# A change to a kernel

A Trainium2 kernel in raw Bass. Each change is traced through the code before it is run; then its result is given, and at the end why.

## The inputs

From the reference program:

~~~python
D_MODEL = 1024
BATCH = 1
SEQ = 128
DEPTH = 2
DEC_BATCH = 1
DEC_SEQ = 512
PAST_LEN = 128
GRID_W = 64
N_EVEN = (DEPTH + 1) // 2
N_ODD = DEPTH // 2
NA_HEADS = 8
NA_HEAD_DIM = 64
NA_ROWS = 8
NA_COLS = 16
MLA_HEADS = 8
MLA_Q_RANK = 384
MLA_KV_RANK = 256
MLA_NOPE_DIM = 64
MLA_ROPE_DIM = 32
MLA_V_DIM = 64
RET_HEADS = 4
RET_DK = D_MODEL // RET_HEADS
RET_DV = 2 * D_MODEL // RET_HEADS
RET_CHUNK = 128
FFN_DIM = ((8 * D_MODEL // 3 + 127) // 128) * 128
N_MOD = 9
Q_BLOCK = 128
ROPE_BASE = 10000.0
EPS = 1e-6
NA_WIDTH = NA_HEADS * NA_HEAD_DIM
MLA_OUT = MLA_HEADS * MLA_V_DIM
EVEN_IN = 3 * NA_WIDTH + MLA_Q_RANK + MLA_KV_RANK + MLA_ROPE_DIM
RET_IN = 2 * RET_HEADS * RET_DK + 3 * RET_HEADS * RET_DV
kernel_name = 'hybrid_diffusion_na_mla_retention_step'
_drawn_inputs = setup_inputs
def setup_inputs(seed: int = 0) -> dict:
    key = jax.random.key(seed)
    ks = iter(jax.random.split(key, 32))
    f32 = jnp.float32
    D = D_MODEL
    def nrm(shape, scale):
        return jax.random.normal(next(ks), shape, f32) * scale
    base_decay = jnp.log(1.0 - 2.0 ** (-5.0 - jnp.arange(RET_HEADS, dtype=f32)))
    return {
        'x_prompt': nrm((BATCH, SEQ, D), 1.0),
        'x_sample': nrm((DEC_BATCH, DEC_SEQ, D), 1.0),
        'c': nrm((DEC_BATCH, D), 1.0),
        'cache_na_k': nrm((DEC_BATCH, N_EVEN, PAST_LEN, NA_HEADS, NA_HEAD_DIM), 1.0),
        'cache_na_v': nrm((DEC_BATCH, N_EVEN, PAST_LEN, NA_HEADS, NA_HEAD_DIM), 1.0),
        'cache_mla_ckv': nrm((DEC_BATCH, N_EVEN, PAST_LEN, MLA_KV_RANK), 1.0),
        'cache_mla_krope': nrm((DEC_BATCH, N_EVEN, PAST_LEN, MLA_ROPE_DIM), 1.0),
        'state_ret': nrm((DEC_BATCH, N_ODD, 2, RET_HEADS, RET_DK, RET_DV), 0.5),
        'c_ctx': nrm((D,), 1.0),
        'norm_g': 1.0 + nrm((DEPTH, 3, D), 0.05),
        'ada_w': nrm((DEPTH, D, N_MOD * D), 0.5 * D ** -0.5),
        'ada_b': nrm((DEPTH, N_MOD * D), 0.02),
        'ffn_w13': nrm((DEPTH, 2, D, 2 * FFN_DIM), D ** -0.5),
        'ffn_w2': nrm((DEPTH, 2, FFN_DIM, D), FFN_DIM ** -0.5),
        'mix_w_in': nrm((N_EVEN, D, EVEN_IN), D ** -0.5),
        'mla_q_norm': 1.0 + nrm((N_EVEN, MLA_Q_RANK), 0.05),
        'mla_kv_norm': 1.0 + nrm((N_EVEN, MLA_KV_RANK), 0.05),
        'mla_w_uq': nrm((N_EVEN, MLA_Q_RANK, MLA_HEADS * (MLA_NOPE_DIM + MLA_ROPE_DIM)), MLA_Q_RANK ** -0.5),
        'mla_w_ukv': nrm((N_EVEN, MLA_KV_RANK, MLA_HEADS * (MLA_NOPE_DIM + MLA_V_DIM)), MLA_KV_RANK ** -0.5),
        'na_rpb': nrm((N_EVEN, NA_HEADS, 2 * NA_ROWS - 1, 2 * NA_COLS - 1), 0.05),
        'mix_w_out': nrm((N_EVEN, NA_WIDTH + MLA_OUT, D), (NA_WIDTH + MLA_OUT) ** -0.5),
        'ret_w_in': nrm((N_ODD, D, RET_IN), D ** -0.5),
        'ret_log_decay': base_decay[None, None, :] * (1.0 + nrm((N_ODD, 2, RET_HEADS), 0.1)),
        'ret_w_out': nrm((N_ODD, RET_HEADS * RET_DV, D), (RET_HEADS * RET_DV) ** -0.5),
        'final_norm_g': 1.0 + nrm((D,), 0.05),
    }
def setup_inputs(seed=0):
    import zlib
    import numpy as np
    out = dict(_drawn_inputs(seed))
    spreads = {}
    factors = {'cache_na_k': 3.336,
     'cache_mla_ckv': 6.46,
     'cache_mla_krope': 8.0,
     'mla_q_norm': 8.0,
     'na_rpb': 64.0}
    for name, (base, spread) in spreads.items():
        noise = np.random.default_rng([zlib.crc32(name.encode()), seed]).standard_normal(out[name].shape)
        drawn = base * np.exp(spread * noise) if base else spread * noise
        out[name] = __import__('jax').numpy.asarray(drawn.astype(out[name].dtype))
    for name, factor in factors.items():
        out[name] = (out[name] * factor).astype(out[name].dtype)
    return out
~~~

## The kernel

This version passes the check below. Parts that the changes do not touch are left out, as marked.

~~~python
import math
from contextlib import ExitStack
import numpy as np
import concourse.bass as bass
from concourse import mybir
D = 1024
P = 128
KD = D // P
NCTX, NLAT, PAST = 128, 512, 128
T = NCTX + NLAT
HT = T // 2
NT = T // P
GRID_W = 64
ROWS = NLAT // GRID_W
NAH, NAD, NA_ROWS, NA_COLS = 8, 64, 8, 16
MLH, QR, KVR, NOPE, ROPE, VD = 8, 384, 256, 64, 32, 64
RH, DK, DV = 4, 256, 512
# ... lines 18 to 22 left out
RING = 4
# ... lines 24 to 28 left out
ADA_RING = 4
# ... lines 30 to 47 left out
def lat_of(ap):
    return ap[:, NCTX:T]
def build(nc, a):
# ... lines 51 to 53 left out
    with ctx:
        base = -(-nc.sbuf_base // 32) * 32
        cursor = [base]
        def place(name, cols, dt=fp32, at=None):
            off = cursor[0] if at is None else at
            t = nc.alloc_sbuf_tensor_at(name, [P, cols], dt, offset=off)
            if at is None:
                cursor[0] += -(-cols // 8) * 32
            return t[:, :]
# ... lines 63 to 66 left out
        x = place("x", KD * T).rearrange("p (k t) -> p k t", k=KD)
        h_at = cursor[0]
        h2f = place("h2", KD * 2 * T, f32r)
# ... lines 70 to 74 left out
        rope_mla = place("rope_mla", NLAT)
        rope_tmp = place("rope_tmp", NLAT)
# ... lines 77 to 102 left out
        g2f = place("g2", KD * 2 * T, f32r)
        g2 = g2f.rearrange("p (k s t) -> p k s t", k=KD, s=2)
        e_at = g_at + 4 * 2 * T * 4
        f_at = g_at + 8 * 2 * T * 4
        tmp_s = place("tmp_s", 2 * T, at=f_at).rearrange("p (a t) -> p a t", a=2)
        tmp_g = place("tmp_g", 2 * T, at=f_at + 2 * T * 4).rearrange("p (a t) -> p a t", a=2)
        tmp_q = place("tmp_q", 2 * T, at=f_at + 4 * T * 4).rearrange("p (a t) -> p a t", a=2)
        end = nc.sbuf_usable_end // 32 * 32
        ada_at = end - (ADA_RING * BW + 2 * BW) * 4
        ada = place("ada", ADA_RING * BW, at=ada_at).rearrange("p (r c) -> p r c", r=ADA_RING)
        acc = place("acc", 2 * BW, at=ada_at + ADA_RING * BW * 4).rearrange("p (s c) -> p s c", s=2)
        el = [e_at]
        def over(name, cols, limit):
            t = place(name, cols, at=el[0])
# ... lines 117 to 119 left out
        qa = over("qa", 4 * T, ada_at).rearrange("p (k t) -> p k t", k=4)
        ka = over("ka", 4 * (PAST + T), ada_at).rearrange("p (k t) -> p k t", k=4)
        stage = el[0]
        cqr = over("cqr", 3 * T, ada_at).rearrange("p (k t) -> p k t", k=3)
        ckvr = over("ckvr", 2 * (PAST + T), ada_at).rearrange("p (k t) -> p k t", k=2)
        esq = over("esq", 2 * T, ada_at).rearrange("p (a t) -> p a t", a=2)
        el[0] = stage
        sb01 = over("sb01", 2 * T, ada_at).rearrange("p (a t) -> p a t", a=2)
        sb2 = place("sb2", T, at=diag_at)
        sbs = [sb01[:, 0, :], sb01[:, 1, :], sb2]
        pt = over("pt", 5 * NLAT, ada_at).rearrange("p (k q) -> p k q", k=5)
        bias = over("bias", 2 * 14 * GRID_W, ada_at).rearrange("p (a c) -> p a c", a=2)
        qb = place("qb", 4 * T, at=e_at).rearrange("p (k t) -> p k t", k=4)
        kb = place("kb", 4 * (PAST + T), at=e_at + 4 * T * 4).rearrange("p (k t) -> p k t", k=4)
        yx = place("yx", 2 * T, at=e_at).rearrange("p (a t) -> p a t", a=2)
# ... lines 135 to 140 stand in the diff
        rg = over("rg", 2 * NT * DV, end).rearrange("p (s t c) -> p s t c", s=2, t=NT)
        rq = over("rq", 2 * T, end).rearrange("p (k t) -> p k t", k=2)
        rk_at = el[0]
        rk = over("rk", 2 * T, end).rearrange("p (k t) -> p k t", k=2)
        rqd = place("rqd", 4 * 2 * P, at=rk_at).rearrange("p (a k c) -> p a k c", a=4, k=2)
# ... lines 146 to 153 left out
        ps = ctx.enter_context(nc.psum_tensor("ps", [P, 8, 512], fp32))
# ... lines 155 to 161 left out
        def sem(name):
            names[name] = ctx.enter_context(nc.semaphore(name))
            return names[name]
        wt_load = [sem(f"wt_load{i}") for i in range(RING)]
        wt_hi, wt_lo = sem("wt_hi"), sem("wt_lo")
        wt_free = sem("wt_free")
        const_ld, x_ld = sem("const_ld"), sem("x_ld")
        sc_done = sem("sc_done")
        ada_load = [sem(f"ada_load{i}") for i in range(ADA_RING)]
        ada_op, ada_mm, ada_ev = sem("ada_op"), sem("ada_mm"), sem("ada_ev")
        ada_rowc = sem("ada_rowc")
        silu_done = sem("silu_done")
        up_free = sem("up_free")
# ... lines 175 to 181 stand in the diff
        pool_step = sem("pool_step")
        em_ev, em_kr, v_ev = sem("em_ev"), sem("em_kr"), sem("v_ev")
        em_ld, em_ld2, em_ld3, em_ld4 = sem("em_ld"), sem("em_ld2"), sem("em_ld3"), sem("em_ld4")
        esq_done, est_mm = sem("esq_done"), sem("est_mm")
        e_var, e_pow, e_diag, e_rb = sem("e_var"), sem("e_pow"), sem("e_diag"), sem("e_rb")
        c_n, c_hi, c_lo = sem("c_n"), sem("c_hi"), sem("c_lo")
        s_mm, s_neg, s_exp, s_p = sem("s_mm"), sem("s_neg"), sem("s_exp"), sem("s_p")
        t_mm, t_ev, pv_mm = sem("t_mm"), sem("t_ev"), sem("pv_mm")
        o_hi, o_lo = sem("o_hi"), sem("o_lo")
        rp_rep = sem("rp_rep")
        bias_ld = [sem("bias_ld0"), sem("bias_ld1")]
        bias_rdy = sem("bias_rdy")
        kb_rope, q_rope, mq_ev, mk_ev = sem("kb_rope"), sem("q_rope"), sem("mq_ev"), sem("mk_ev")
        vb_ev = sem("vb_ev")
        out_done = sem("out_done")
        r_ld, r_lg, r_tab, r_tabm = sem("r_ld"), sem("r_lg"), sem("r_tab"), sem("r_tabm")
        r_rope, r_ev, r_kt, r_ktev = sem("r_rope"), sem("r_ev"), sem("r_kt"), sem("r_ktev")
        r_at, r_atev, r_qd = sem("r_at"), sem("r_atev"), sem("r_qd")
        r_umm, r_omm, r_supd, r_s0 = sem("r_umm"), sem("r_omm"), sem("r_supd"), sem("r_s0")
        r_bn, r_rs, r_on, r_gt = sem("r_bn"), sem("r_rs"), sem("r_on"), sem("r_gt")
        r_sx, r_sxout, r_y, r_yt = sem("r_sx"), sem("r_sxout"), sem("r_y"), sem("r_yt")
        y_rdy = sem("y_rdy")
# ... lines 204 to 206 left out
        UNITS = [(h, b) for h in range(NAH) for b in (1, 2, 3, 4, 0)]
        NU = len(UNITS)
# ... lines 209 to 214 left out
        def _(sp):
# ... lines 216 to 236 left out
            for k in range(KD):
                sp.wait_ge(y_rdy, k + 1)
                sp.dma_start(a["yT"][:, k, :], tmp_q[:, k, :] if k < 2 else tmp_s[:, k - 2, :] if k < 4
# ... lines 240 to 243 left out
        def _(pool):
            def ada_rows(b, slot, free):
                pool.wait_ge(ada_op, free) if free is not None else None
                pool.dma_start(ada[:, slot, :], a["ada"][b] if isinstance(b, int)
                               else a["ada"][bass.ds(b, 1)].rearrange("o p c -> (o p) c")).then_inc(ada_load[slot], 16)
            def ada_until(b0, b1):
                for b in range(b0, b1):
                    ada_rows(b, b % ADA_RING, 2 * (b - ADA_RING) + 2 if b >= ADA_RING else None)
            def ada_loop(b0, b1):
                n, rest = divmod(b1 - b0, ADA_RING)
                if n:
                    with pool.Fori(0, n) as i:
                        for u in range(ADA_RING):
                            ada_rows(i * ADA_RING + (b0 + u), (b0 + u) % ADA_RING,
# ... lines 258 to 263 stand in the diff
            pool.dma_start(a["rp_rep"].rearrange("r (e w) -> r e w", w=RPW),
                           a["rpb"].rearrange("r (o w) -> r o w", o=1).to_broadcast([NAH * RPR, RP_REP, RPW])
                           ).then_inc(rp_rep, 16)
            ada_until(0, 16 + ADA_RING)
            norm_pow(0)
            ada_loop(16 + ADA_RING, 8 * 8 + ADA_RING)
            norm_pow(1)
            pool.wait_ge(e_var, 1)
            pool.tensor_tensor(nrs[:, 0:2 * NT], nvar[:, 0:2 * NT], mhalf[:, 0:2 * NT], ALU.pow).then_inc(e_pow, 1)
            pool.wait_ge(rp_rep, 16)
            pool.wait_ge(c_lo, 5)
            pool.wait_ge(est_mm, 5)
            pool.wait_ge(c_hi, 6)
            steps = 0
            for h in range(NAH):
                if h >= 2:
                    pool.wait_ge(s_neg, 5 * (h - 2) + 4)
# ... lines 281 to 287 left out
                pool.tensor_tensor(b3, b3, colmask.rearrange("p (o n) -> p o n", o=1).to_broadcast([P, 14, GRID_W]),
                                   ALU.add).then_inc(bias_rdy, 1)
            norm_pow(2)
            ada_loop(8 * 8 + ADA_RING, 14 * 8 + ADA_RING)
            norm_pow(3)
            ada_loop(14 * 8 + ADA_RING, ADA_VECS * 8)
# ... lines 294 to 343 left out
        def _(act):
            def split(n, slot):
# ... lines 346 to 349 left out
                act.activation(w2[:, slot, 0, :], raw[:, slot, :], ACT.Copy).then_inc(wt_hi, 1)
            def split_in(i, b, off):
                slot = (b + off) % RING
                act.wait_ge(wt_load[slot], i * 16 + 16 * ((b + off) // RING + 1))
                act.wait_ge(wt_free, i * RING + (b + off + 1))
# ... lines 355 to 363 stand in the diff
                    if 8 * nn + k >= 2:
                        act.wait_ge(h_lo, 8 * nn + k - 1)
                    for part, st in ((ctx_of, 0), (lat_of, 1)):
                        ins = act.activation(part(tmp_g[:, k % 2, :]), part(tmp_s[:, k % 2, :]), ACT.Identity,
                                             bias=mod[:, NMOD * l + 3 * s, k, st:st + 1], scale=amul[:, k, st:st + 1])
                    ins.then_inc(n_h, 1)
                    act.wait_ge(n_h, 8 * nn + k + 1)
                    act.activation(h2[:, k, 0, :], tmp_g[:, k % 2, :], ACT.Copy).then_inc(h_hi, 1)
            def ffn(q):
                b0 = FFN_AT[q]
                for r, nf in enumerate(ROUNDS):
                    rb = b0 + 24 * r
                    f0 = FT * q + 8 * r
                    with act.Fori(0, nf // 2) as i:
                        for u in range(2):
# ... lines 379 to 383 left out
                            act.activation(g2[:, bass.ds(i * 2 + u, 1), 0, :].rearrange("p o t -> p (o t)"),
                                           tmp_g[:, u, :], ACT.Copy).then_inc(g_hi, 1)
# ... lines 386 to 400 left out
            for j in range(2):
                act.wait_ge(ada_op, 16 * (j + 1))
                act.activation(acc[0:2, j, :], bank2(j)[0:2, :], ACT.Copy).then_inc(ada_rowc, 1)
            norm_hi(0, 0, 0)
# ... lines 405 to 411 stand in the diff
            for e in range(13):
                split(n0 + e + LEAD, (n0 + e + LEAD) % RING)
                act.wait_ge(wt_free, done(n0 + e))
                dst = (qa[:, e, :] if e < 4 else ka[:, e - 4, PAST:] if e < 8 else cqr[:, e - 8, :] if e < 11
                       else ckvr[:, e - 11, PAST:])
                act.activation(dst, pair(e % 4), ACT.Copy).then_inc(em_ev, 1)
            for j in range(5):
                if j < 4:
                    split(n0 + 13 + j + LEAD, (n0 + 13 + j + LEAD) % RING)
                if j >= 2:
                    act.wait_ge(est_mm, j - 1)
                else:
                    act.wait_ge(em_ev, 13)
                src = cqr[:, j, :] if j < 3 else ckvr[:, j - 3, PAST:]
                act.activation(esq[:, j % 2, :], src, ACT.Square).then_inc(esq_done, 1)
            split(n0 + 17 + LEAD, (n0 + 17 + LEAD) % RING)
            act.wait_ge(wt_free, done(n0 + 17))
            act.dma_start(va[:, 4, :], a["cache_v"]).then_inc(em_ld3, 16)
            for t in range(NT):
                act.activation(va[:, 5 if t == 0 else t - 1, :], ps[:, (4 + t) % 8, :], ACT.Copy).then_inc(v_ev, 1)
            act.wait_ge(em_ev, 13)
            act.wait_ge(v_ev, NT)
            for e in range(4):
                act.dma_start(a["new_k"][:, e], ctx_of(ka[:, e, PAST:])).then_inc(out_done, 16)
            act.dma_start(a["new_v"], va[:, 5, :]).then_inc(out_done, 16)
# ... lines 437 to 439 left out
            for j in range(3):
                act.wait_ge(c_n, j + 1)
                act.activation(cq2[:, j, 0, :], cqr[:, j, :], ACT.Copy).then_inc(c_hi, 1)
            for j in range(2):
                act.wait_ge(c_n, 4 + j)
                act.activation(ckv2[:, j, 0, :], ckvr[:, j, :], ACT.Copy).then_inc(c_hi, 1)
            for j in range(2):
                act.dma_start(a["new_ckv"][:, j], ctx_of(ckvr[:, j, PAST:])).then_inc(em_ld4, 16)
            act.wait_ge(em_ld4, 32)
            act.activation(negmax[:, 3:4], mhalf[:, 0:1], ACT.Copy).then_inc(c_hi, 1)
            def exp_unit(g, na):
                h, b = UNITS[g % NU]
                act.wait_ge(s_neg, g + 1)
                nk = P if b == 0 else T
                if na and b:
                    act.activation(sbs[g % 3], sbs[g % 3], ACT.Exp, bias=negmax[:, g % 3:g % 3 + 1],
                                   accum_out=rsum[:, g % 3:g % 3 + 1]).then_inc(s_exp, 1)
                else:
                    if g >= 3:
                        act.wait_ge(t_mm, g - 2)
                    act.activation(sbs[g % 3][:, 0:nk], bank2(g % 2)[:, 0:nk], ACT.Exp,
                                   bias=negmax[:, g % 3:g % 3 + 1],
                                   scale=NAD ** -0.5 if na else (NOPE + ROPE) ** -0.5,
                                   accum_out=rsum[:, g % 3:g % 3 + 1]).then_inc(s_exp, 1)
# ... lines 464 to 478 stand in the diff
                act.activation(ctx_of(g2[:, p, 0, :]), ps[:, 7, 0:P], ACT.Copy
                               ).then_inc(o_hi, 1)
            for g in range(NU):
                exp_unit(g, True)
# ... lines 483 to 486 left out
            pt_evac(NU - 1)
# ... lines 488 to 490 left out
            for s in range(4):
                act.dma_start(kb[64:96, s, 0:PAST], a["cache_kr"]).then_inc(em_ld4, 16)
# ... lines 493 to 495 left out
            for t in range(6):
                act.activation(va[:, t, :], ps[:, t, :], ACT.Copy).then_inc(vb_ev, 1)
            for p in range(4):
# ... lines 499 to 502 left out
                for hh in range(2):
                    act.activation(qb[0:NOPE, s0 + hh, :], pair(hh)[0:NOPE], ACT.Copy).then_inc(mq_ev, 1)
                for hh in range(2):
                    act.activation(kb[0:NOPE, s0 + hh, :],
                                   pair(2, (PAST + T) // 2)[NOPE * hh:NOPE * hh + NOPE], ACT.Copy).then_inc(mk_ev, 1)
                for g in range(NU + 10 * p, NU + 10 * p + 10):
                    exp_unit(g, False)
                    if g > NU + 10 * p:
                        pt_evac(g - 1)
                pt_evac(NU + 10 * p + 9)
# ... lines 513 to 519 left out
            for m in (6, 7):
                norm_sq(m, 2, EM_X + 8 + m + 1)
            norm_hi(2, 0, 2)
            ffn(1)
            norm_hi(3, 1, 0)
# ... lines 525 to 531 stand in the diff
            act.dma_start(lgd, a["decay"].rearrange("(o c) -> o c", o=1).to_broadcast([P, 8])).then_inc(r_ld, 16)
            for hd in range(RH):
                n0r = RET_AT + RET_HEAD_BLOCKS * hd
                split(n0r + LEAD, (n0r + LEAD) % RING)
                split(n0r + 1 + LEAD, (n0r + 1 + LEAD) % RING)
# ... lines 537 to 552 left out
                for t in range(NT):
                    act.activation(rv[:, t, :], ps[:, t, :], ACT.Copy).then_inc(r_ev, 1)
                act.wait_ge(r_tab, 4 * hd + 4)
                for t in range(NT):
                    act.wait_ge(r_kt, NT * hd + t + 1)
                    for s in range(2):
                        c = s * RH + hd
                        ins = act.activation(rkt[:, s, t, :], ps[:, 5 + t % 3, 0:DK], ACT.Copy,
# ... lines 561 to 578 left out
                for j in range(4):
                    act.wait_ge(r_yt, 4 * hd + j + 1)
                    act.activation(lat_of(g2[:, j, 0, :]), ps[:, 2 * j, :], ACT.Copy)
                    act.activation(ctx_of(g2[:, j, 0, :]), ps[:, 2 * j + 1, 0:P],
                                   ACT.Copy).then_inc(o_hi, 1)
# ... lines 584 to 594 left out
        def _(dve):
# ... lines 596 to 607 left out
            def ada_rows(j, k0, k1):
                for k in range(k0, k1):
                    slot = k % ADA_RING
                    dve.wait_ge(ada_load[slot], j * 32 + 16 * (k // ADA_RING + 1))
                    for s in range(2):
                        if k:
                            dve.wait_ge(ada_op, j * 16 + (2 * k + s - 1))
                            dve.scalar_tensor_tensor(acc[:, s, :], ada[:, slot, :], sc[:, k, s:s + 1], acc[:, s, :],
                                                     ALU.mult, ALU.add).then_inc(ada_op, 1)
# ... lines 617 to 620 left out
            def ada_out(j, bank, col):
                dve.wait_ge(ada_mm, j + 1)
                src = ps[:, bank, col:col + 16].rearrange("p (m s) -> p m s", s=2)
# ... lines 624 to 628 left out
                dve.tensor_tensor(dst, src, b.to_broadcast([P, KD, 2]), ALU.add).then_inc(ada_ev, 1)
            def rstd_diag(count, nn_done, var_sem, pow_sem, diag_sem, first):
                dve.wait_ge(pow_sem, nn_done)
                dve.tensor_tensor(diag, ident.rearrange("p (o c) -> p o c", o=1).to_broadcast([P, NT, P]),
                                  nrs[:, first:first + NT].rearrange("p (t o) -> p t o", o=1).to_broadcast([P, NT, P]),
                                  ALU.mult).then_inc(diag_sem, 1)
            def norm(nn, l, s):
                dve.wait_ge(ada_ev, NMOD * l + 3 * s + 2)
# ... lines 637 to 643 stand in the diff
                for k in range(KD + 1):
                    if k < KD:
                        if 8 * nn + k >= 2:
                            dve.wait_ge(n_h, 8 * nn + k - 1)
                        dve.tensor_tensor(tmp_s[:, k % 2, :], x[:, k, :], pair(2), ALU.mult).then_inc(n_u, 1)
                    if k >= 1:
                        dve.wait_ge(h_hi, 8 * nn + k)
                        dve.tensor_tensor(h2[:, k - 1, 1, :], tmp_g[:, (k - 1) % 2, :],
                                          h2[:, k - 1, 0, :].bitcast(fp32), ALU.subtract).then_inc(h_lo, 1)
            def add_to_x(m, pr, g, count):
                if count > 8:
                    dve.wait_ge(x_upd, count - 8)
                for part, st in ((ctx_of, 0), (lat_of, 1)):
                    ins = dve.scalar_tensor_tensor(part(x[:, m, :]), part(pair(pr)),
                                                   g[:, m, st:st + 1], part(x[:, m, :]), ALU.mult, ALU.add)
                ins.then_inc(x_upd, 1)
            def ffn(q, l, s):
                b0 = FFN_AT[q]
                for r, nf in enumerate(ROUNDS):
# ... lines 663 to 665 left out
                    step = 2 if jl is None else 4
                    with dve.Fori(0, nf // step) as i:
                        for u in range(step):
# ... lines 669 to 674 left out
                            if jl is not None and u == 3:
# ... lines 676 to 681 left out
                            at = bass.ds(tiles(u), 1)
                            dve.tensor_tensor(g2[:, at, 1, :].rearrange("p o t -> p (o t)"), tmp_g[:, u % 2, :],
                                              g2[:, at, 0, :].rearrange("p o t -> p (o t)").bitcast(fp32),
                                              ALU.subtract).then_inc(g_lo, 1)
                            if jl is not None and u < 3:
# ... lines 687 to 690 left out
                    for m in range(KD):
# ... lines 692 to 695 left out
                        if jd is not None and m < KD - 1:
                            ada_rows(jd, m + 1 if m else 0, m + 2)
                    if jd is not None:
# ... lines 699 to 718 left out
            link(dve.tensor_tensor(rope_mla[0:32, :], rope_mla[0:32, :], rope_tmp[0:32, :], ALU.add))
# ... lines 720 to 723 left out
            dve.wait_ge(est_mm, 5)
            dve.tensor_scalar(nvar[:, 0:NT], ps[:, 2, 0:NT], 1.0 / QR, EPS, ALU.mult, ALU.add)
            dve.tensor_scalar(nvar[:, NT:2 * NT], ps[:, 2, 8:8 + NT], 1.0 / KVR, EPS, ALU.mult, ALU.add
# ... lines 727 to 734 left out
            for j in range(2):
                dve.scalar_tensor_tensor(ckvr[:, j, PAST:], ckvr[:, j, PAST:], gq[:, 3 + j:4 + j],
# ... lines 737 to 745 left out
            def scores(g, na):
                h, b = UNITS[g % NU]
# ... lines 748 to 750 left out
                if na and b:
# ... lines 752 to 754 left out
                    at = (6 - 2 * (b - 1)) * GRID_W
                    dve.scalar_tensor_tensor(sbs[g % 3][:, 0:NLAT], src[:, 0:NLAT], NAD ** -0.5,
                                             bias[:, h % 2, at:at + NLAT], ALU.mult, ALU.add)
                    link(dve.tensor_scalar(sbs[g % 3][:, NLAT:T], src[:, NLAT:T], NAD ** -0.5, None, ALU.mult))
                    dve.tensor_reduce(nm, sbs[g % 3], AX.X, ALU.max, negate=True).then_inc(s_neg, 1)
                else:
                    nk = P if b == 0 else T
                    link(dve.tensor_reduce(nm, src[:, 0:nk], AX.X, ALU.max, negate=True))
                    dve.tensor_scalar(nm, nm, NAD ** -0.5 if na else (NOPE + ROPE) ** -0.5, None, ALU.mult
                                      ).then_inc(s_neg, 1)
            def normalise(g):
                h, b = UNITS[g % NU]
                nk = P if b == 0 else T
                dve.wait_ge(s_exp, g + 1)
# ... lines 769 to 772 left out
            def o_part(p, base):
                dve.wait_ge(o_hi, base + p + 1)
                dve.tensor_tensor(lat_of(g2[:, p, 1, :]), ps[:, 6, :],
                                  lat_of(g2[:, p, 0, :]).bitcast(fp32), ALU.subtract)
                dve.tensor_tensor(ctx_of(g2[:, p, 1, :]), ps[:, 7, 0:P],
                                  ctx_of(g2[:, p, 0, :]).bitcast(fp32), ALU.subtract).then_inc(o_lo, 1)
            scores(0, True)
            for g in range(NU):
                if g + 1 < NU:
# ... lines 782 to 793 left out
            for s in range(4):
                dve.tensor_copy(lat_of(kb[64:96, s, PAST:]), rope_mla[0:32])
                dve.tensor_copy(ctx_of(kb[64:96, s, PAST:]), rope_mla[32:64, 0:P]
                                ).then_inc(kb_rope, 1)
            for p in range(4):
# ... lines 799 to 801 left out
                for hh in range(2):
# ... lines 803 to 807 left out
                    dve.tensor_tensor(lat_of(qb[64:96, s, :]), lat_of(qb[64:96, s, :]), rope_tmp[64:96], ALU.add
                                      ).then_inc(q_rope, 1)
                    dve.wait_ge(q_rope, 2 * p + hh + 1)
                g0 = NU + 10 * p
# ... lines 812 to 831 left out
            def rotate(dst, e, scaled, count):
# ... lines 833 to 848 left out
                dve.tensor_tensor(lat_of(dst), lat_of(dst), rtmp, ALU.add
                                  ).then_inc(r_rope, 1)
                dve.wait_ge(r_rope, count)
            for hd in range(RH):
# ... lines 853 to 868 left out
                for i, (t, s, reads, makes) in enumerate(STEPS):
# ... lines 870 to 876 left out
                    dve.tensor_scalar(hst[:, g % 2, 0:1], bnmv[:, g % 2, 1:2], EPS, None, ALU.add).then_inc(r_bn, 1)
                    if makes:
# ... lines 879 to 884 left out
                        else:
# ... lines 886 to 889 left out
                            dve.scalar_tensor_tensor(rst[:, s, :], rst[:, s, :], cdec[:, c:c + 1], uu,
                                                     ALU.mult, ALU.add).then_inc(r_supd, 1)
                            ups += 1
                for t in range(NT):
                    dve.wait_ge(r_gt, NSTEP * (hd + 1))
                    dve.tensor_tensor(rg[:, 0, t, :], rg[:, 0, t, :], rg[:, 1, t, :], ALU.add).then_inc(r_y, 1)
                for j in range(4):
# ... lines 897 to 899 left out
                    dve.tensor_tensor(ctx_of(g2[:, j, 1, :]), ps[:, 2 * j + 1, 0:P],
                                      ctx_of(g2[:, j, 0, :]).bitcast(fp32), ALU.subtract).then_inc(o_lo, 1)
                for j in range(4):
                    n = n0r + 16 + j
                    split(n + LEAD)
                    dve.wait_ge(wt_free, done(n))
                    for m in (2 * j, 2 * j + 1):
# ... lines 907 to 913 stand in the diff
            for k in range(KD):
                dst = (tmp_q[:, k] if k < 2 else tmp_s[:, k - 2] if k < 4 else tmp_g[:, k - 4] if k < 6
                       else yx[:, k - 6])
                dve.scalar_tensor_tensor(dst, x[:, k, :], gcol[:, 6, k:k + 1], pair(2),
                                         ALU.mult, ALU.mult).then_inc(y_rdy, 1)
        @block.tensor
        def _(pe):
            def have(n, i=None):
                pe.wait_ge(wt_lo, n + 1 if i is None else i * RING + (n + 1))
            def ch_tile(n, pr, rhs, cols=P, kts=KD, base=0, width=HT, start_wait=None, free=True):
                slot = n % RING
                for k in range(kts):
                    if start_wait:
                        start_wait(k)
                    for wi, ri in ((0, 0), (0, 1), (1, 0)):
                        for half in range(2):
                            at = base + k * cols
                            mm = pe.matmul(pair_half(pr, half, width),
                                           w2[:, slot, wi, at:at + cols], rhs(k, ri)[:, half * width:(half + 1) * width],
                                           start=(k == 0 and wi == 0 and ri == 0),
                                           stop=(k == kts - 1 and wi == 1))
                if free:
                    mm.then_inc(wt_free, 1)
                return mm
            def ch_tiles(ns, prs, h_wait):
                for k in range(KD):
                    h_wait(k)
                    for n, pr in zip(ns, prs):
                        for wi, ri in ((0, 0), (0, 1), (1, 0)):
                            for half in range(2):
                                mm = pe.matmul(pair_half(pr, half), w2[:, n % RING, wi, k * P:(k + 1) * P],
# ... lines 945 to 947 left out
                        if k == KD - 1:
                            mm.then_inc(wt_free, 1)
# ... lines 950 to 953 left out
            def ada_reduce(j, bank, col):
                pe.wait_ge(ada_op, j * 16 + 16)
                for m in range(KD):
                    for s in range(2):
# ... lines 958 to 971 stand in the diff
                                   diag.rearrange("p t c -> p (t c)")[:, half * HT:(half + 1) * HT],
                                   start=True, stop=True)
                return mm
            def norm_rb(nn):
                pe.wait_ge(n_diag, nn + 1)
                broadcast_rstd(2).then_inc(n_rb, 1)
            def ffn(q, nn):
                b0 = FFN_AT[q]
                xb = FFN_X[q]
                for r, nf in enumerate(ROUNDS):
# ... lines 982 to 984 left out
                    step = 2 if jl is None else 4
                    if r and ADA_PLAN[q][r - 1][1] is not None:
                        pe.wait_ge(ada_ev, ADA_PLAN[q][r - 1][1] + 1)
                    with pe.Fori(0, nf // step) as i:
                        for u in range(step):
# ... lines 990 to 994 left out
                            ch_tiles((n, n + 1), (2 * (u % 2), 2 * (u % 2) + 1),
                                     lambda k: pe.wait_ge(h_lo, 8 * nn + k + 1) if r == 0 and u == 0 else None)
                            if jl is not None and u == 3:
                                ada_reduce(i + jl, 6, 0)
                    for m in range(KD):
                        n = rb + 2 * nf + m
                        lag = 3 if r == 2 else 4
                        if m >= lag:
                            pe.wait_ge(x_upd, xb + 8 * r + m - lag + 1)
# ... lines 1004 to 1021 stand in the diff
                    pe.wait_ge(ada_load[k % ADA_RING], 32 * j + 16 * (k // ADA_RING + 1))
                    for c in range(2):
                        mm = pe.matmul(ps[0:2, 2 * j + c, :], sc[:, k, :], ada[:, k % ADA_RING, c * 512:(c + 1) * 512],
                                       start=(k == 0), stop=(k == KD - 1))
                    mm.then_inc(ada_op, 2)
            for j in range(2):
                pe.wait_ge(ada_rowc, j + 1)
                for m in range(KD):
                    mm = pe.matmul(ps[:, 7 - 2 * j, 2 * m:2 * m + 2], acc[0:2, j, m * P:(m + 1) * P],
                                   ident[0:2, 0:2], start=True, stop=True)
                mm.then_inc(ada_mm, 1)
            norm_rb(0)
            ffn(0, 0)
# ... lines 1035 to 1042 left out
            def tok_tiles(n_first, blocks, src, ktot, tiles, bank_of, wait_of, ones_tile=tok_tile):
                for u in range(blocks):
                    n = n_first + u
                    have(n)
                    for kk in range(2):
                        k = 2 * u + kk
                        for t in tiles:
                            if k == 0:
                                wait_of(t)
                            for ri, wi in ((0, 0), (1, 0), (0, 1)):
                                mm = pe.matmul(ps[:, bank_of(t), :], ones_tile(src(k, ri), t),
                                               w2[:, n % RING, wi, kk * 512:(kk + 1) * 512],
                                               start=(k == 0 and ri == 0 and wi == 0), stop=(k == ktot - 1 and wi == 1))
                    mm.then_inc(wt_free, 1)
            def v_wait(t):
                pe.wait_ge(em_ev, 13)
            tok_tiles(n0 + 14, 4, of_h, KD, range(NT), lambda t: (4 + t) % 8, v_wait)
# ... lines 1060 to 1066 stand in the diff
            pe.wait_ge(v_ev, NT)
            broadcast_rstd(2).then_inc(e_rb, 1)
# ... lines 1069 to 1075 stand in the diff
                else:
                    s = 2 * (h // 2 % 2) + h % 2
                    q, k = qb[0:NOPE + ROPE, s, :], kb[0:NOPE + ROPE, s, :]
                lhs = tok_tile(q, b)
                if b == 0:
                    mm = pe.matmul(ps[:, 2 * (g % 2), 0:P], lhs,
                                   ctx_of(k[:, PAST:]), start=True, stop=True)
                else:
                    pe.matmul(ps[:, 2 * (g % 2), :], lhs, lat_of(k[:, PAST:]),
                              start=True, stop=True)
                    mm = pe.matmul(ps[:, 2 * (g % 2) + 1, 0:P], lhs, k[:, 0:PAST], start=True, stop=True)
                mm.then_inc(s_mm, 1)
            def weight_mm(g, na):
                h, b = UNITS[g % NU]
                pe.wait_ge(s_p, g + 1)
                if g >= 1:
                    pe.wait_ge(t_ev, g)
                src = sbs[g % 3]
                for kt in range(1 if b == 0 else 5):
                    mm = pe.transpose(bank2(2)[:, kt * P:(kt + 1) * P], src[:, kt * P:(kt + 1) * P], ident)
# ... lines 1096 to 1114 stand in the diff
                score_mm(g0, na)
                score_mm(g0 + 1, na)
                for g in range(g0, g1):
                    if g + 2 < g1:
                        score_mm(g + 2, na)
# ... lines 1120 to 1126 left out
            attend(0, NU, True)
            pe.wait_ge(o_lo, 4)
            def out_proj(n, xb, lag, stats_nn=None):
                for j in range(4):
                    have(n + j)
                    for v in range(2):
                        m = 2 * j + v
                        if m >= lag:
# ... lines 1135 to 1146 stand in the diff
                if t == 4:
                    return ap[:, 0:PAST]
                return tok_tile(ap[:, PAST:], 0 if t == 5 else t + 1)
            tok_tiles(n0 + 22, 1, lambda k, ri: ckv2[:, k, ri, :], 2, range(6), lambda t: t, lambda t: None, ckv_tile)
            pe.wait_ge(vb_ev, 6)
            for p in range(4):
                n = n0 + 23 + p
                have(n)
                for hh in range(2):
                    ch_tile(n, hh, lambda k, ri: cq2[:, k, ri, :], kts=3, base=hh * 3 * P, free=False)
                ch_tile(n, 2, lambda k, ri: ckv2[:, k, ri, :], kts=2, base=6 * P, width=(PAST + T) // 2)
# ... lines 1158 to 1163 left out
                attend(NU + 10 * p, NU + 10 * p + 10, False)
                pe.wait_ge(o_lo, 4 + p + 1)
# ... lines 1166 to 1169 left out
            for hd in range(RH):
# ... lines 1171 to 1181 left out
                for t in range(NT):
                    if t >= 3:
                        pe.wait_ge(r_ktev, NT * hd + t - 2)
                    for d in range(2):
                        mm = pe.matmul(ps[:, 5 + t % 3, d * P:(d + 1) * P], tok_tile(rk[:, d, :], t),
                                       ident, is_transpose=True, start=True, stop=True)
                    mm.then_inc(r_kt, 1)
                for t in range(NT):
# ... lines 1190 to 1194 left out
                    for d in range(2):
                        rhs = tok_tile(rq[:, d, :], t)
                        mm = pe.matmul(ps[:, b, 0:P], tok_tile(rk[:, d, :], t), rhs, start=(d == 0), stop=(d == 1))
                    mm.then_inc(r_at, 1)
# ... lines 1199 to 1208 left out
                for i, (t, s, reads, makes) in enumerate(STEPS):
# ... lines 1210 to 1214 left out
                    mm = pe.matmul(ps[:, ob, :], rat[:, s, t, :], rv[:, t, :], start=True, stop=not reads)
                    if not reads:
                        mm.then_inc(r_omm, 1)
# ... lines 1218 to 1226 left out
                    if reads:
# ... lines 1228 to 1231 left out
                        for d in range(2):
                            mm = pe.matmul(ps[:, ob, :], rqd[:, nq % 4, d, :], rst[:, s, d * DV:(d + 1) * DV],
                                           start=False, stop=(d == 1))
                        nq += 1
                        mm.then_inc(r_omm, 1)
                pe.wait_ge(r_ev, 15 * hd + 15)
                pe.wait_ge(r_on, NSTEP * (hd + 1))
                for j in range(4):
                    for t in range(NT):
                        pe.wait_ge(r_y, NT * hd + t + 1)
                        dst = ps[:, 2 * j + 1, 0:P] if t == 0 else ps[:, 2 * j, (t - 1) * P:t * P]
                        mm = pe.transpose(dst, rg[:, 0, t, j * P:(j + 1) * P], ident)
                    mm.then_inc(r_yt, 1)
                pe.wait_ge(o_lo, 8 + 4 * (hd + 1))
# ... lines 1246 to 1249 left out
def stream_blocks(w):
    out = np.zeros((NBLOCKS, P, BW), np.float32)
    at = [0]
    def put(*parts):
        c = 0
        for part in parts:
            k, _, cols = part.shape
            out[at[0], :, c:c + k * cols] = part.transpose(1, 0, 2).reshape(P, k * cols)
            c += k * cols
        at[0] += 1
# ... lines 1260 to 1312 left out
    assert at[0] == NBLOCKS
    return out
def shape_constants():
    f = np.float32
    base = f(10000.0)
    pos = np.arange(NLAT)
    c = {"ident": np.eye(P, dtype=f), "ones": np.ones((P, P), f), "mhalf": np.full((P, 16), -0.5, f)}
    def angles(p, half):
        inv = base ** (-np.arange(half, dtype=f) / f(half))
# ... lines 1322 to 1324 left out
    t = np.zeros((P, NLAT), f)
# ... lines 1326 to 1329 left out
    for at, p in ((0, np.arange(ROWS)), (8, np.arange(GRID_W))):
        g = angles(p, DK // 4)
        cols = slice(at, at + len(p))
# ... lines 1333 to 1356 left out
def columns(v):
    return v.reshape(-1, P).T
def kernel(**inputs):
# ... lines 1360 to 1373 left out
    arrays["xT"] = xt.T.reshape(KD, P, T).transpose(1, 0, 2)
    arrays["cache_k"] = w["cache_na_k"][0, 0].reshape(PAST, 4, P).transpose(2, 1, 0)
    arrays["cache_v"] = w["cache_na_v"][0, 0].reshape(PAST, NAH * NAD)
    arrays["cache_ckv"] = w["cache_mla_ckv"][0, 0].reshape(PAST, 2, P).transpose(2, 1, 0)
    arrays["cache_kr"] = w["cache_mla_krope"][0, 0].T
# ... lines 1379 to 1382 left out
    outs = {"yT": (P, KD, T), "new_k": (P, 4, NCTX), "new_v": (P, NAH * NAD), "new_ckv": (P, 2, NCTX),
# ... lines 1384 to 1394 left out
    y = got["yT"].transpose(1, 0, 2).reshape(D, T).T
    state = got["new_state"].reshape(RH, 2, P, 2, DV).transpose(1, 0, 3, 2, 4).reshape(1, 1, 2, RH, DK, DV)
    return (np.ascontiguousarray(y[:NCTX]).reshape(1, NCTX, D), np.ascontiguousarray(y[NCTX:]).reshape(1, NLAT, D),
# ... lines 1398 to 1400 left out
            np.ascontiguousarray(got["new_kr"].T).reshape(1, 1, NCTX, ROPE),
            np.ascontiguousarray(state))
~~~

## The check

Each version is built for the chip and then run in the instruction-level simulator with its race detector on. The run must end, and the outputs must be finite and agree with the reference within bounds. A version can fail by a data race, a semaphore race, a deadlock, NaN or inf, wrong values, a read of memory that it has not written, or a refusal by the build. The simulator fills memory that was never written with NaN and refuses most reads of bytes that still belong to an earlier tile.

## Change 1, to the kernel above

~~~diff
--- before.py
+++ after.py
@@ -135,6 +135,7 @@
         cq2 = h2
         ckv2 = h2f[:, 3 * 2 * T:3 * 2 * T + 4 * (PAST + T)].rearrange("p (k s t) -> p k s t", k=2, s=2)
         va = place("va", 6 * NLAT, at=h_at + (3 * 2 * T + 4 * (PAST + T)) * 4).rearrange("p (t c) -> p t c", t=6)
+        pt_ctx = place("pt_ctx", P, at=h_at + (3 * 2 * T + 4 * (PAST + T) + 6 * NLAT) * 4)
         el[0] = g_at
         rv = over("rv", NT * DV, e_at).rearrange("p (t c) -> p t c", t=NT)
         rkt = over("rkt", 2 * NT * DK, e_at).rearrange("p (s t c) -> p s t c", s=2, t=NT)
@@ -175,7 +176,7 @@
         g_hi = sem("g_hi")
         g_lo = sem("g_lo")
         x_upd = sem("x_upd")
-        sq_done, st_mm = sem("sq_done"), sem("st_mm")
+        sq_done, sq_add, st_mm = sem("sq_done"), sem("sq_add"), sem("st_mm")
         n_var, n_pow, n_diag, n_rb = sem("n_var"), sem("n_pow"), sem("n_diag"), sem("n_rb")
         n_u, n_h, h_hi, h_lo = sem("n_u"), sem("n_h"), sem("h_hi"), sem("h_lo")
         dve_step = sem("dve_step")
@@ -258,6 +259,11 @@
                                      i * (2 * ADA_RING) + (2 * (b0 + u - ADA_RING) + 2))
                 ada_until(b1 - rest, b1)
             def norm_pow(nn):
+                for k in range(1, KD - 1):
+                    pool.wait_ge(sq_done, 8 * nn + k + 1)
+                    if k > 1:
+                        pool.wait_ge(sq_add, 6 * nn + k - 1)
+                    pool.tensor_tensor(tmp_q[:, 0, :], tmp_q[:, 0, :], tmp_q[:, 1, :], ALU.add).then_inc(sq_add, 1)
                 pool.wait_ge(n_var, nn + 1)
                 pool.wait_ge(const_ld, 160)
                 pool.tensor_tensor(nrs[:, 0:NT], nvar[:, 0:NT], mhalf[:, 0:NT], ALU.pow).then_inc(n_pow, 1)
@@ -355,9 +361,11 @@
                 act.activation(w2[:, slot, 0, :], raw[:, slot, :], ACT.Copy).then_inc(wt_hi, 1)
             def norm_sq(k, nn, ready):
                 act.wait_ge(x_upd, ready) if ready else act.wait_ge(x_ld, 16)
-                if 8 * nn + k >= 2:
-                    act.wait_ge(st_mm, 8 * nn + k - 1)
-                act.activation(tmp_q[:, k % 2, :], x[:, k, :], ACT.Square).then_inc(sq_done, 1)
+                if k >= 2:
+                    act.wait_ge(sq_add, 6 * nn + k - 1)
+                elif nn:
+                    act.wait_ge(st_mm, nn)
+                act.activation(tmp_q[:, min(k, 1), :], x[:, k, :], ACT.Square).then_inc(sq_done, 1)
             def norm_hi(nn, l, s):
                 for k in range(KD):
                     act.wait_ge(n_u, 8 * nn + k + 1)
@@ -405,7 +413,7 @@
             ffn(0)
             norm_hi(1, 0, 1)
             n0 = EM_AT
-            act.wait_ge(st_mm, 16)
+            act.wait_ge(st_mm, 2)
             act.wait_ge(h_lo, 16)
             act.dma_start(ka[:, :, 0:PAST], a["cache_k"]).then_inc(em_ld, 16)
             act.dma_start(ckvr[:, :, 0:PAST], a["cache_ckv"]).then_inc(em_ld2, 16)
@@ -464,15 +472,15 @@
             def pt_evac(g):
                 h, b = UNITS[g % NU]
                 act.wait_ge(t_mm, g + 1)
-                if b in (0, 1) and g >= 4:
-                    act.wait_ge(pv_mm, 2 * (g // 5) + (1 if b == 0 else 0))
+                if g >= 5:
+                    act.wait_ge(pv_mm, g - 4)
                 if b == 0:
-                    act.activation(pt[:, 0, 0:P], ps[:, 4, 0:P], ACT.Copy).then_inc(t_ev, 1)
+                    act.activation(pt_ctx, ps[:, 4, 0:P], ACT.Copy).then_inc(t_ev, 1)
                 else:
                     act.activation(pt[:, :, (b - 1) * P:b * P],
                                    bank2(2)[:, 0:T].rearrange("p (k q) -> p k q", k=5), ACT.Copy).then_inc(t_ev, 1)
             def o_part(p, base):
-                act.wait_ge(pv_mm, 4 * (base + p) + 4)
+                act.wait_ge(pv_mm, 10 * (base + p) + 10)
                 if p == 0 and base:
                     act.wait_ge(wt_free, done(n0 + 21))
                 act.activation(lat_of(g2[:, p, 0, :]), ps[:, 6, :], ACT.Copy)
@@ -525,7 +533,7 @@
             ffn(2)
             norm_hi(4, 1, 1)
             act.wait_ge(ada_ev, ADA_VECS)
-            act.wait_ge(st_mm, 40)
+            act.wait_ge(st_mm, 5)
             act.wait_ge(h_lo, 40)
             act.dma_start(rcon.rearrange("p a c -> p (a c)"), a["rcon"]).then_inc(r_ld, 16)
             act.dma_start(rpos, a["rpos"]).then_inc(r_ld, 16)
@@ -637,7 +645,7 @@
                 link(dve.tensor_scalar(amul, mod[:, NMOD * l + 3 * s + 1], 1.0, None, ALU.add))
                 link(dve.tensor_tensor(amul, amul, gcol[:, 3 * l + s, :].rearrange("p (m o) -> p m o", o=1)
                                        .to_broadcast([P, KD, 2]), ALU.mult))
-                dve.wait_ge(st_mm, 8 * nn + 8)
+                dve.wait_ge(st_mm, nn + 1)
                 dve.tensor_scalar(nvar[:, 0:NT], ps[:, 6, 0:NT], 1.0 / D, EPS, ALU.mult, ALU.add).then_inc(n_var, 1)
                 rstd_diag(NT, nn + 1, n_var, n_pow, n_diag, 0)
                 dve.wait_ge(n_rb, nn + 1)
@@ -907,7 +915,7 @@
                         add_to_x(m, m % 3 if hd == RH - 1 else m % 4, mod[:, NMOD + 5], RET_X + 8 * hd + m + 1)
             norm(5, 1, 2)
             ffn(3, 1, 2)
-            dve.wait_ge(st_mm, 56)
+            dve.wait_ge(st_mm, 7)
             dve.tensor_scalar(nvar[:, 0:NT], ps[:, 6, 0:NT], 1.0 / D, EPS, ALU.mult, ALU.add).then_inc(n_var, 1)
             rstd_diag(NT, 7, n_var, n_pow, n_diag, 0)
             dve.wait_ge(n_rb, 7)
@@ -958,14 +966,16 @@
                         mm = pe.matmul(ps[:, bank, col + 2 * m + s:col + 2 * m + s + 1], acc[:, s, m * P:(m + 1) * P],
                                        ones[:, 0:1], start=True, stop=True)
                 mm.then_inc(ada_mm, 1)
-            def square_sum(buf, t_cols, bank, first, done_sem):
+            def square_sum(buf, t_cols, bank, first):
                 for t in range(NT):
                     mm = pe.matmul(ps[:, bank, t_cols + t:t_cols + t + 1], tok_tile(buf, t), ones[:, 0:1],
                                    start=first and t == 0, stop=True, skip_group_check=True)
-                mm.then_inc(done_sem, 1)
-            def norm_mm(k, nn):
-                pe.wait_ge(sq_done, 8 * nn + k + 1)
-                square_sum(tmp_q[:, k % 2, :], 0, 6, k == 0, st_mm)
+                return mm
+            def norm_sum(nn):
+                pe.wait_ge(sq_add, 6 * nn + 6)
+                square_sum(tmp_q[:, 0, :], 0, 6, True)
+                pe.wait_ge(sq_done, 8 * nn + 8)
+                square_sum(tmp_q[:, 1, :], 0, 6, False).then_inc(st_mm, 1)
             def broadcast_rstd(pr):
                 for half in range(2):
                     mm = pe.matmul(pair_half(pr, half), ones,
@@ -1004,18 +1014,14 @@
                         have(n)
                         ch_tile(n, m % lag, of_g, kts=nf, start_wait=(
                             lambda k: pe.wait_ge(g_lo, f0 + k + 3)) if m == 0 else None)
-                        if r == 2 and m >= 2:
-                            norm_mm(m - 2, nn + 1)
                     if jd is not None:
                         pe.wait_ge(x_upd, xb + 8 * r + 5)
                         ada_reduce(jd, 0, 0)
                     if r == 2:
-                        norm_mm(6, nn + 1)
-                        norm_mm(7, nn + 1)
+                        norm_sum(nn + 1)
                 norm_rb(nn + 1)
             pe.wait_ge(const_ld, 160)
-            for k in range(KD):
-                norm_mm(k, 0)
+            norm_sum(0)
             pe.wait_ge(sc_done, 1)
             for j in range(2):
                 for k in range(KD):
@@ -1060,7 +1066,7 @@
             pe.wait_ge(em_kr, 1)
             for j in range(5):
                 pe.wait_ge(esq_done, j + 1)
-                square_sum(esq[:, j % 2, :], 0 if j < 3 else 8, 2, j == 0, est_mm)
+                square_sum(esq[:, j % 2, :], 0 if j < 3 else 8, 2, j == 0).then_inc(est_mm, 1)
             pe.wait_ge(e_diag, 1)
             broadcast_rstd(1).then_inc(e_rb, 1)
             pe.wait_ge(e_diag, 2)
@@ -1069,7 +1075,7 @@
             def score_mm(g, na):
                 h, b = UNITS[g % NU]
                 if g >= 2:
-                    pe.wait_ge(s_exp, g - 1)
+                    pe.wait_ge(s_neg if g < NU and UNITS[g - 2][1] else s_exp, g - 1)
                 if na:
                     r0 = NAD * (h % 2)
                     q, k = qa[r0:r0 + NAD, h // 2, :], ka[r0:r0 + NAD, h // 2, :]
@@ -1096,19 +1102,16 @@
                 mm.then_inc(t_mm, 1)
             def value_mm(g, na):
                 h, b = UNITS[g % NU]
-                if b not in (0, 4):
-                    return
                 pe.wait_ge(t_ev, g + 1)
-                pr = g // 10
-                if h % 2 == 0 and pr:
-                    pe.wait_ge(o_lo, pr)
+                if h % 2 == 0 and b == 1 and g >= 10:
+                    pe.wait_ge(o_lo, g // 10)
                 r0 = 64 * (h % 2)
-                if b == 4:
+                if b:
                     for kt in range(5):
-                        mm = pe.matmul(ps[r0:r0 + 64, 6, :], va[:, kt, h * 64:h * 64 + 64], pt[:, kt, :],
-                                       start=(kt == 0), stop=(kt == 4))
+                        mm = pe.matmul(ps[r0:r0 + 64, 6, (b - 1) * P:b * P], va[:, kt, h * 64:h * 64 + 64],
+                                       pt[:, kt, (b - 1) * P:b * P], start=(kt == 0), stop=(kt == 4))
                 else:
-                    mm = pe.matmul(ps[r0:r0 + 64, 7, 0:P], va[:, 5, h * 64:h * 64 + 64], pt[:, 0, 0:P],
+                    mm = pe.matmul(ps[r0:r0 + 64, 7, 0:P], va[:, 5, h * 64:h * 64 + 64], pt_ctx,
                                    start=True, stop=True)
                 mm.then_inc(pv_mm, 1)
             def attend(g0, g1, na):
@@ -1135,12 +1138,8 @@
                             pe.wait_ge(x_upd, xb + m - lag + 1)
                         mm = ch_tile(n + j, m % lag, of_g, kts=4, base=v * 4 * P, free=False)
                     mm.then_inc(wt_free, 1)
-                    if stats_nn is not None and j >= 1:
-                        norm_mm(2 * j - 2, stats_nn)
-                        norm_mm(2 * j - 1, stats_nn)
                 if stats_nn is not None:
-                    norm_mm(6, stats_nn)
-                    norm_mm(7, stats_nn)
+                    norm_sum(stats_nn)
             out_proj(n0 + 18, EM_X, 4)
             pe.wait_ge(x_upd, EM_X + 8)
             def ckv_tile(ap, t):
~~~

### Trace

1. Hunks in diff order.
   - Placement: `pt_ctx`, P columns, inside the h2 region after `va`.
   - Semaphores: `sq_add` is new.
   - Pool `norm_pow`: six adds of `tmp_q[:, 1, :]` into `tmp_q[:, 0, :]`, each incrementing `sq_add`, before the `n_var` wait.
   - ACT `norm_sq`: slot `min(k, 1)`, with waits on `sq_add` or `st_mm`.
   - ACT: `st_mm` 16 becomes 2.
   - ACT `pt_evac` and `o_part`: new `pv_mm` counts, and the context block goes to `pt_ctx`.
   - ACT: `st_mm` 40 becomes 5.
   - DVE: `st_mm` thresholds become `nn + 1` and 7.
   - PE: `square_sum` returns its matmul, and `norm_sum` replaces `norm_mm` (bank 6).
   - PE: the calls in `ffn`, at the start and in `out_proj` change.
   - PE: `est_mm` is incremented at the call.
   - PE `score_mm`: waits on `s_neg` or `s_exp`.
   - PE `value_mm`: runs for every unit, on a 128-column slice of bank 6, or on bank 7.

2. Placement. `va` starts at column 3·2·640 + 4·768 = 6912 of h2 and takes 3072 columns, ending at 9984. `pt_ctx` takes 9984 to 10112. h2 has 8·2·640 = 10240 columns, so it stays inside and beyond `va`. Its writer is ACT's `activation(pt_ctx, ps[:, 4, 0:P], ...)`, and its reader waits on `t_ev >= g + 1`. The first read follows a write.

3. Squares protocol, nn = 0, values only. ACT k=0 writes slot 0 and k=1 writes slot 1, giving `sq_done` = 2. Pool k=1 waits for 2, adds, and `sq_add` = 1. ACT k=2 waits `sq_add >= 1` before overwriting slot 1. Pool k=2 waits `sq_done >= 3` and `sq_add >= 1`. The last trip, Pool k=6, waits `sq_done >= 7` and `sq_add >= 5`, and makes 6. ACT k=7 waits for 6 and writes slot 1. PE sums slot 0 (k=0..6) after 6, then slot 1 (k=7) after `sq_done >= 8`. The total covers all eight squares. For nn = 3, the first ACT write waits `st_mm >= 3`, which follows PE's reads for nn = 2. The data flow is sound.

4. PSUM flags in `norm_sum`: only slot 0, t = 0 has start true. Its clear covers bank 6, columns t = 1..4 overwrite on clear bits, and slot 1 adds on set bits. That is the accumulation rule the Trainium skill's PSUM page gives. Both Pool operands and the output are SBUF fp32, so GpSimd's lack of PSUM access is not touched.

5. Where do the new Pool adds stand in Pool's queue? For nn = 0 they are inside `norm_pow(0)`. The printed order is the `rp_rep` DMA, then `ada_until(0, 16 + ADA_RING)`, then `norm_pow(0)`. So every wait inside `ada_until(0, 20)` must pass before the first add.
   - b = 0..3: free is None, and the loads are issued at once.
   - b = 4: free = 2·(4 − 4) + 2 = 2, so `pool.wait_ge(ada_op, 2)`.
   - b = 12: free = 18.
   - b = 19: free = 2·15 + 2 = 32.

6. Who raises `ada_op` to 2? On PE, `mm.then_inc(ada_op, 2)` sits in the `for j in range(2): for k in range(KD)` loop. Its printed predecessors are:
   `pe.wait_ge(const_ld, 160)`
   `norm_sum(0)`
   `pe.wait_ge(sc_done, 1)`.
   `norm_sum(0)` opens with `pe.wait_ge(sq_add, 6 * nn + 6)`, which is `sq_add >= 6`. The only increment of `sq_add` is the Pool add in `norm_pow`. PE therefore needs Pool to be past `ada_until(0, 20)`, and Pool at b = 4 needs PE to be past `norm_sum(0)`.

7. Can another engine supply `ada_op`? DVE's `ada_rows` also increments it. Its printed calls are in `ffn` with `jd`, and `dve.ffn` follows the first `norm`. That norm waits `ada_ev >= 2`, which needs `ada_mm`. The first `ada_mm` increments come from PE's transposes after the blocked loop. DVE's first vectors also cannot be j = 0 or 1, because PE and ACT handle those (`act.wait_ge(ada_op, 16 * (j + 1))`, then `ada_rowc`). Some DVE lines in `ffn` and around it are left out, but that function comes after the norm. DVE cannot break the cycle.

8. Does ACT break it? `norm_sq(0, ...)` and `norm_sq(1, ...)` for nn = 0 can run, since they wait only on `x_ld`. `norm_sq(2, ...)` waits `sq_add >= 1` and stops. ACT issues no add and no `ada_op`. In the old code PE's `norm_mm(k, 0)` needed only ACT's `sq_done`, and ACT needed only PE's `st_mm`, so Pool was free to wait for PE. Moving the sums to Pool behind the weight ring closes the loop. The end state is Pool at `ada_op >= 2` with 0, PE at `sq_add >= 6` with 0, and ACT at `sq_add >= 1` with 0.

9. Remaining places, briefly.
   - `pt_evac(g)` waits `pv_mm >= g - 4`. At g = 5 (h = 1, b = 1) it needs unit 0, which read the same pt columns. At g = 9 (b = 0) it needs unit 4, the previous `pt_ctx` reader. Counts and slots agree, because `value_mm` now increments once per unit.
   - `o_part` waits 10·(base + p) + 10, which is ten units per head pair.
   - `value_mm` at g = 10 (h = 2, b = 1) waits `o_lo >= 1`. Later units of the pair follow on the same PE queue.
   - Slice matmuls in bank 6 start a group after the previous slice has stopped. Cleared bits leave finished columns' data intact.

10. `score_mm(g)` waits `s_neg >= g - 1` when unit g − 2 is not a context unit. `s_neg` comes from the reduce over `sbs`, after both DVE reads of the score banks, and `exp_unit` then reads only `sbs`. The b = 0 units still use `s_exp`, where ACT reads PSUM. That frees the banks correctly.

11. `st_mm` thresholds 2, 5 and 7 match one increment per norm. At 2, Pool's adds for nn = 1 precede PE's increment, so the ckvr DMA over `tmp_q` is covered. No second fault is found here.

12. Weighing. The cycle of steps 5 to 8 lies in the opening section, depends on no timing and holds on every schedule. No printed line before it points to a race or a build refusal. The forecast is a hang before the first norm completes: Pool waits for `ada_op`, and PE waits for `sq_add`.

Verdict before the run: it deadlocks (chance of passing: 2 in 100).

### Result

The version deadlocked.

~~~text
DeadlockException: Deadlock detected!
simulate(): machine quiescent with 45 timeline(s) still parked — deadlock:
  core 0 I-162: parked on SemWait { wait: SyncWait { sync_type: semaphore, id: 104, ant_name: Some("wt_hi"), wait_mode: sem_ge_reg, wait_value: None, wait_reg: Some("SP_tmp_159") }, receive_overhead_ns: 0 }
  core 0 I-216: parked on SemWait { wait: SyncWait { sync_type: semaphore, id: 114, ant_name: Some("ada_op"), wait_mode: sem_ge_imm, wait_value: Some(2), wait_reg: None }, receive_overhead_ns: 8 }
  core 0 I-3794: parked on SemWait { wait: SyncWait { sync_type: semaphore, id: 115, ant_name: Some("ada_mm"), wait_mode: sem_ge_imm, wait_value: Some(1), wait_reg: None }, receive_overhead_ns: 7 }
  core 0 I-8392: parked on SemWait { wait: SyncWait { sync_type: semaphore, id: 124, ant_name: Some("sq_add"), wait_mode: sem_ge_imm, wait_value: Some(6), wait_reg: None }, receive_overhead_ns: 29 }
[cut]
~~~

## Trying a fix

Steps 5 to 8 found this cycle: I-216, parked on `ada_op` 2, is Pool's `ada_until`; I-8392, on `sq_add` 6, is PE's `norm_sum(0)`. The list is cut. Only norm 0's adds must precede the ring waits; its pow must still follow them.

~~~diff
--- before.py
+++ after.py
@@ -259,5 +259,5 @@
                                      i * (2 * ADA_RING) + (2 * (b0 + u - ADA_RING) + 2))
                 ada_until(b1 - rest, b1)
-            def norm_pow(nn):
+            def norm_add(nn):
                 for k in range(1, KD - 1):
                     pool.wait_ge(sq_done, 8 * nn + k + 1)
@@ -265,4 +265,7 @@
                         pool.wait_ge(sq_add, 6 * nn + k - 1)
                     pool.tensor_tensor(tmp_q[:, 0, :], tmp_q[:, 0, :], tmp_q[:, 1, :], ALU.add).then_inc(sq_add, 1)
+            def norm_pow(nn):
+                if nn:
+                    norm_add(nn)
                 pool.wait_ge(n_var, nn + 1)
                 pool.wait_ge(const_ld, 160)
@@ -271,5 +274,7 @@
                            a["rpb"].rearrange("r (o w) -> r o w", o=1).to_broadcast([NAH * RPR, RP_REP, RPW])
                            ).then_inc(rp_rep, 16)
-            ada_until(0, 16 + ADA_RING)
+            ada_until(0, ADA_RING)
+            norm_add(0)
+            ada_until(ADA_RING, 16 + ADA_RING)
             norm_pow(0)
             ada_loop(16 + ADA_RING, 8 * 8 + ADA_RING)
~~~

The first four loads wait for nothing, and the six adds then need only ACT's squares, so PE gets `sq_add` 6 and goes on to raise `ada_op`. Counts stay as they were. The risk is a later norm: its adds follow `ada_loop`, whose last wait before `norm_pow(1)` is `ada_op` 128. Those vectors likely end before the third round of `ffn(0)`, but the plan is left out. A pass is likely. Chance of passing: 85 in 100.

The patched version passed the check.

The run confirms that the patch cures the fault, and ACT's and PE's lines stay as changed; the simulator passed, and no chip ran it. It tests no hunk alone. "Its pow must still follow them" is too strong: norm 0 needs vectors 0 and 1, so blocks 0 to 15; the waits for blocks 16 to 19, 26 to 32, could follow the pow. The forecast's "third round" remains a guess at left-out lines.

## Why change 1 failed

Each engine meets its waits in its own program order, as the code shows, so work appended to a queue inherits every wait ahead of it. Before the change no sum of squares that PE needed passed through Pool's queue, so Pool's ring waits could stand first. The Trainium skill's page on debugging hangs names unsatisfiable semaphore waits as a cause of hangs, so a chip would hang too (not run).

The trace in hindsight. The forecast was right, by the real cause; steps 5 and 6 decided it, and they hold. Step 10 is false as worded for the later units: the code also asks `g < NU`, so from g = 40 on every `score_mm` waits on `s_exp`, whatever unit g − 2 is; this is the safe side and changes nothing in the verdict. Step 7 rested partly on left-out DVE lines; the parked wait on `ada_mm` >= 1 supports it. Step 8 placed ACT at `sq_add` >= 1 from an unprinted call, and the cut message does not show it. The deadlock alone settles nothing about steps 9 to 11, but the patched version keeps those lines and raised no fault in the simulator.

To carry over. When work moves to another engine's queue, list every wait already ahead of it there, and check that none needs, directly or through other engines, progress that can come only after the moved work. A wait for progress that comes before the moved work is needed is safe.
